# A change to a kernel

A Trainium2 kernel in raw Bass. Each change is traced through the code before it is run; then its result is given, and at the end why.

## The inputs

From the reference program:

~~~python
D_MODEL = 1024
BATCH = 1
SEQ = 512
DEPTH = 2
N_A_LAYERS = DEPTH // 2
N_B_LAYERS = DEPTH - N_A_LAYERS
CONV_KERNEL = 31
HEAD_DIM = 64
N_HEADS = D_MODEL // HEAD_DIM
DILATED_GROUPS = ((128, 1), (512, 4), (2048, 16))
N_DGROUPS = len(DILATED_GROUPS)
GROUP_WIDTH = N_HEADS * HEAD_DIM
BLOCK = 128
ROPE_THETA = 10000.0
N_EXPERT_GROUPS = 4
EXPERTS_PER_GROUP = 4
N_EXPERTS = N_EXPERT_GROUPS * EXPERTS_PER_GROUP
TOP_K_INNER = 2
D_EXPERT = D_MODEL // 2
EPS = 1e-6
kernel_name = "yoco_conformer_dilated_attn_hmoe"
_drawn_inputs = setup_inputs
def setup_inputs(seed: int = 0) -> dict:
    key = jax.random.key(seed)
    ks = jax.random.split(key, 24)
    f32 = jnp.float32
    D = D_MODEL
    def nrm(k, shape, fan_in):
        return jax.random.normal(k, shape, f32) * (fan_in ** -0.5)
    def gain(k, shape):
        return 1.0 + 0.05 * jax.random.normal(k, shape, f32)
    def bias(k, shape):
        return 0.02 * jax.random.normal(k, shape, f32)
    return {
        "x": jax.random.normal(ks[0], (BATCH, SEQ, D), f32),
        "a_norm": gain(ks[1], (N_A_LAYERS, D)),
        "a_w_in": nrm(ks[2], (N_A_LAYERS, D, 2 * D), D),
        "a_b_in": bias(ks[3], (N_A_LAYERS, 2 * D)),
        "a_w_dw": nrm(ks[4], (N_A_LAYERS, CONV_KERNEL, D), CONV_KERNEL),
        "a_b_dw": bias(ks[5], (N_A_LAYERS, D)),
        "a_ln_g": gain(ks[6], (N_A_LAYERS, D)),
        "a_ln_b": bias(ks[7], (N_A_LAYERS, D)),
        "a_w_out": nrm(ks[8], (N_A_LAYERS, D, D), D),
        "a_b_out": bias(ks[9], (N_A_LAYERS, D)),
        "kv_norm": gain(ks[10], (D,)),
        "w_kv": nrm(ks[11], (D, 2 * N_DGROUPS * GROUP_WIDTH), D),
        "b_norm": gain(ks[12], (N_B_LAYERS, D)),
        "b_w_q": nrm(ks[13], (N_B_LAYERS, D, N_DGROUPS * GROUP_WIDTH), D),
        "b_w_o": nrm(ks[14], (N_B_LAYERS, GROUP_WIDTH, D), GROUP_WIDTH),
        "ffn_norm": gain(ks[15], (DEPTH, D)),
        "router_group": nrm(ks[16], (DEPTH, D, N_EXPERT_GROUPS), D),
        "router_expert": nrm(ks[17], (DEPTH, N_EXPERT_GROUPS, D, EXPERTS_PER_GROUP), D),
        "w_gate": nrm(ks[18], (DEPTH, N_EXPERTS, D, D_EXPERT), D),
        "w_up": nrm(ks[19], (DEPTH, N_EXPERTS, D, D_EXPERT), D),
        "w_down": nrm(ks[20], (DEPTH, N_EXPERTS, D_EXPERT, D), D_EXPERT),
        "final_norm": gain(ks[21], (D,)),
    }
def setup_inputs(seed=0):
    import zlib
    import numpy as np
    out = dict(_drawn_inputs(seed))
    spreads = {}
    factors = {'kv_norm': 3.571, 'b_norm': 8.0}
    for name, (base, spread) in spreads.items():
        noise = np.random.default_rng([zlib.crc32(name.encode()), seed]).standard_normal(out[name].shape)
        drawn = base * np.exp(spread * noise) if base else spread * noise
        out[name] = __import__('jax').numpy.asarray(drawn.astype(out[name].dtype))
    for name, factor in factors.items():
        out[name] = (out[name] * factor).astype(out[name].dtype)
    return out
~~~

## The kernel

This version passes the check below. Parts that the changes do not touch are left out, as marked.

~~~python
from contextlib import ExitStack
import concourse.bass as bass
from concourse import mybir
ALU = mybir.AluOpType
ACT = mybir.ActivationFunctionType
AX = mybir.AxisListType.X
F32 = mybir.dt.float32
F32R = mybir.dt.float32r
BF16 = mybir.dt.bfloat16
U16 = mybir.dt.uint16
U32 = mybir.dt.uint32
I32 = mybir.dt.int32
P = 128
D = 1024
T = 512
NT = T // P
KT = D // P
# ... lines 18 to 20 left out
NP_HEADS = D // HEAD // 2
# ... lines 22 to 26 left out
EPS = 1e-6
# ... lines 28 to 45 left out
C_BIN, C_BDW, C_LNG, C_LNB, C_ONE, C_TAP, C_WDW = 0, 16, 48, 56, 64, 96, 192
CONV_COLS = C_WDW + len(BY_BANDS) * PH * LAGS * PH
class Steps:
# ... lines 49 to 53 left out
    def wait(self, back=0):
        self.eng.wait_ge(self.sem, self.base + self.n - back)
    def step(self, ins):
        self.mark(ins)
        self.wait()
# ... lines 59 to 68 left out
        self.before = {k: sum(per[:i]) for i, k in enumerate(keys)}
    def at(self, key, n):
        return self.before[key] + n
def build_program(nc, a):
    x, out = a["x"], a["out"]
    xn_dram = [nc.dram_tensor(f"xn_dram{l}", (T, D), F32).ap() for l in range(2)]
    y_dram = [nc.dram_tensor(f"y_dram{l}", (2 * T, D), F32).ap() for l in range(2)]
    u_dram = nc.dram_tensor("u_dram", (KT, P, T), F32).ap()
    c_dram = nc.dram_tensor("c_dram", (KT, P, T), F32).ap()
    x_dram = nc.dram_tensor("x_dram", (T, D), F32).ap()
    with ExitStack() as ctx:
# ... lines 80 to 86 left out
        X = at("X", 0, [P, NT, D])
        HT = at("HT", 16, [P, KT, T])
        HTQ = at("HTQ", 32, [P, KT, T])
        WR = at("WR", 48, [P, 6 * 4096])
        WO = at("WO", 144, [P, KT, D])
        SC = at("SC", 176, [P, 7680])
        ident = at("ident_sb", 206, [P, P])
        c16 = at("c16_sb", 206.5, [P, 3 * P], U16)
        vn = at("vn", 207.25, [P, NORM_COLS])
        ss = at("ss", 207.5, [P, NT])
# ... lines 97 to 99 left out
        spare = at("spare", 207.625, [P, 16])
        eps = spare[:, 12:13]
# ... lines 102 to 107 left out
        WOh, WOl = at("WOh", 112, [P, KT, D], F32R), at("WOl", 144, [P, KT, D], F32R)
        HTh, HTl = at("HTh", 16, [P, KT, T], F32R), at("HTl", 32, [P, KT, T], F32R)
        WBh, WBl = at("WBh", 16, [P, KT // 2, D], F32R), at("WBl", 32, [P, KT // 2, D], F32R)
# ... lines 111 to 125 left out
        PS = [ctx.enter_context(nc.psum_tensor(f"PS{b}", [P, 512], F32)) for b in range(8)]
        c16b = c16[:, :].bitcast(BF16)
        ident_b, before_b, ones_b = c16b[:, 0:P], c16b[:, P:2 * P], c16b[:, 2 * P:3 * P]
        HTf = HT[:, :, :].rearrange("p a b -> p (a b)")
        HTQf = HTQ[:, :, :].rearrange("p a b -> p (a b)")
        def cut(buf, at, *dims):
            n = 1
            for d in dims:
                n *= d
            ap = buf[:, at:at + n]
            if len(dims) == 2:
                return ap.rearrange("p (a b) -> p a b", a=dims[0])
            if len(dims) == 3:
                return ap.rearrange("p (a b c) -> p a b c", a=dims[0], b=dims[1])
            if len(dims) == 4:
                return ap.rearrange("p (a b c d) -> p a b c d", a=dims[0], b=dims[1], c=dims[2])
            return ap
        XN = {"a": cut(HTQf, 0, NT, D), "f0": cut(SC, 0, NT, D), "f1": cut(SC, 0, NT, D),
              "kv": cut(SC, 0, NT, D), "out": cut(WR, 0, NT, D)}
        w_in_sb = [cut(WR, b * 2048, KT, 2, P) for b in range(2)]
        b_out_sb = cut(WR, 3 * 4096, D)
        band = [at(f"band{b}", 108 + 18 * b, [P, PH, LAGS, P]) for b in range(2)]
        SL = at("silu_t", 96, [P, KT, T])
        HTal = at("HTal", 144, [P, KT, T], F32R)
        wih = [at(f"wih{b}", 64 + 8 * b, [P, KT, 2, P], F32R) for b in range(2)]
        wil = [at(f"wil{b}", 80 + 8 * b, [P, KT, 2, P], F32R) for b in range(2)]
        taps_sb = at("taps_sb", 160, [P, PAD + 3 * T])
        upad = taps_sb[:, 0:PAD + T]
        accv = [taps_sb[:, PAD + (b + 1) * T:PAD + (b + 2) * T] for b in range(2)]
        W_U = LAGS - 1 + TP
        uph = [cut(SC, b * PH * W_U, PH, W_U) for b in range(2)]
        o = 2 * PH * W_U
        sig = [cut(SC, o + b * T, T) for b in range(2)]
        o += 2 * T
        ug = [cut(SC, o + b * T, T) for b in range(2)]
        o += 2 * T
        yph = [cut(SC, o + b * T, T) for b in range(2)]
        o += 2 * T
        lnsq = [cut(SC, o + b * T, T) for b in range(2)]
        o += 2 * T
        onesf = cut(SC, o, P)
# ... lines 167 to 173 stand in the diff
        wu = [cut(WR, (2 + b) * 4096, KT, F) for b in range(2)]
        wd = [cut(WR, (4 + b) * 4096, FT, D) for b in range(2)]
        xg = [cut(SC, b * D, D) for b in range(2)]
        gain_row = cut(SC, 6144, D)
        sil = cut(SC, 4096, F)
        hid = cut(SC, 4608, F)
        hidT = cut(SC, 5120, FT, P)
        yst = [cut(SC, 5632 + b * D, D) for b in range(2)]
        rt = cut(SC, 7680 - KT * (EG + E), KT, EG + E)
        yg = [cut(HTf, 0, NT, D), cut(SC, 0, NT, D)]
        o = 0
        def rs(*dims, dt=F32):
            nonlocal o
            n = 1
            for d in dims:
                n *= d
            ap = cut(HTQf, o, *dims)
            o += n
            return ap.bitcast(dt) if dt != F32 else ap
        fixed = 5632
        def cs(*dims):
            nonlocal fixed
            n = 1
            for d in dims:
                n *= d
            fixed += n
            return cut(SC, fixed - n, *dims)
        lg = rs(NT, EG + E)
        RQ = NT * (EG + 1)
        gmax, gsum, gden = rs(NT, 1), rs(NT, 1), rs(NT, 1)
        gexp = rs(NT, EG)
        gsel = rs(NT, EG)
        diff, above = rs(RQ, EG, EG), rs(RQ, EG, EG)
        place = rs(RQ, EG)
        tops_in, tops = rs(2 * NT, E), rs(2 * NT)
        pick = rs(NT, 1)
        def rs16(n):
            return rs(n // 2).bitcast(BF16)
        hot_all = rs16(2 * NT * E).rearrange("p (a b) -> p a b", a=2 * NT)
        hot = [hot_all[:, k * NT:(k + 1) * NT, :].rearrange("p n (g e) -> p n g e", g=EG) for k in range(2)]
        both = rs16(NT * E).rearrange("p (a b) -> p a b", a=NT)
# ... lines 215 to 247 left out
        def ms(*dims, dt=F32):
# ... lines 249 to 253 left out
            ap = SC[:, o:o + w]
# ... lines 255 to 269 left out
        fin_g = cut(WR, 4096, D)
# ... lines 271 to 299 left out
        bout_added, mean_mm, ln_d, ln_sq, var_mm = (sem(s) for s in ("bout_added", "mean_mm", "ln_d", "ln_sq", "var_mm"))
        ln_n, silu_done, wout_mm = (sem(s) for s in ("ln_n", "silu_done", "wout_mm"))
# ... lines 302 to 350 left out
        def _(sp):
# ... lines 352 to 370 left out
            sp.dma_start(gain_row, a["ffn_norm"][0].to_broadcast([P, D])).then_inc(row_in.sem, 16)
            def moe_sp(l):
# ... lines 373 to 410 left out
                if l == 1:
                    sp.wait_ge(gate_mm[1], 2 * last + two + 1)
                    sp.dma_start(fin_g, a["final_norm"].to_broadcast([P, D])).then_inc(fin_in, 16)
# ... lines 414 to 447 left out
            sp.dma_start(gain_row, a["ffn_norm"][1].to_broadcast([P, D])).then_inc(row_in.sem, 16)
# ... lines 449 to 454 left out
        def _(pool):
            steps = Steps(pool, p_steps)
            nc.gpsimd.memset(eps, EPS).then_inc(eps_set, 1)
            for c, s in enumerate(y_free):
                nc.gpsimd.memset(spare[:, c:c + 1], 0.0).then_inc(s, 1)
            nc.gpsimd.memset(onesf, 1.0 / D).then_inc(conv_init, 1)
# ... lines 461 to 466 left out
            for n in range(NT):
                nc.gpsimd.tensor_tensor(X[:, n, :], X[:, n, :], b_out_sb, ALU.add).then_inc(bout_added, 1)
            def moe_pool(l):
# ... lines 470 to 484 left out
                def gather(b, n):
# ... lines 486 to 489 left out
                    if b > 0 or not isinstance(n, int) or n > 0:
                        nc.gpsimd.tensor_tensor(idle[:, :], ident[:, 0:1], ident[:, 0:1], ALU.mult)
                    pool.indirect_dma_start(xg[b], None, xn_dram[l], bass.IndirectOffsetOnAxis(ap=scol[b], axis=0),
                                            bounds_check=T - 1, oob_is_err=False).then_inc(gathered[l][b], 16)
                def scatter(b, n):
# ... lines 495 to 497 left out
                    nc.gpsimd.tensor_tensor(idle[:, :], ident[:, 0:1], ident[:, 0:1], ALU.mult)
# ... lines 499 to 507 left out
                def stored(n):
                    for b in range(2):
                        pool.wait_ge(y_stored[l][b], n * 16)
                    nc.gpsimd.tensor_tensor(spare[:, 7:8], ident[:, 0:1], ident[:, 0:1], ALU.mult).then_inc(y_free[l], 1)
# ... lines 512 to 532 left out
            steps.step(nc.gpsimd.memset(Vs[:, :, :, :, :], 1.0))
            steps.step(nc.gpsimd.memset(KQ[HEAD:P, :, :, :], 0.0))
            for h in range(2):
                steps.step(nc.gpsimd.memset(Kh[h][HEAD:HEAD + 1, :, :], 1.0))
            pool.wait_ge(x_spilled, NT * 16)
            steps.step(nc.gpsimd.memset(QKh[HEAD:P, :, :, :].bitcast(F32), 0.0))
            nc.gpsimd.memset(idle[:, :], 0.0).then_inc(att_init, 1)
            with pool.Fori(0, NP_HEADS) as i:
                for t in range(6):
# ... lines 542 to 545 left out
                    for h in range(2):
# ... lines 547 to 551 left out
                        nc.gpsimd.tensor_tensor(to, cos, sin, ALU.add).then_inc(rope_done, 1)
            moe_pool(1)
        @block.scalar
        def _(act):
            act.dma_start(ident[:, :], a["ident"]).then_inc(const_in, 16)
# ... lines 557 to 559 left out
            act.dma_start(b_out_sb, a["b_out"].to_broadcast([P, D])).then_inc(bout_in, 16)
            act.dma_start(rt.rearrange("p a b -> p (a b)"), a["router"][0]).then_inc(rt_in.sem, 16)
            def norm_act(k):
                def square(n):
# ... lines 564 to 567 left out
                    nc.scalar.activation(XN[k][:, n, :], X[:, n, :], ACT.Square, accum_out=ss[:, n:n + 1]).then_inc(sq_done.sem, 1)
                if k == "a":
                    act.wait_ge(eps_set, 1)
                nc.scalar.activation(spare[:, 13:14], eps, ACT.Sqrt)
                for n in range(NT):
                    square(n)
                    act.wait_ge(sq_done.sem, sq_done.at(k, n + 1))
                    nc.scalar.activation(rstd[:, n:n + 1], ss[:, n:n + 1], ACT.Sqrt, bias=eps, scale=1.0 / D).then_inc(std_ready.sem, 1)
                if k == "out":
                    return
                if k == "kv":
                    for s in range(2):
                        leading(s, 16, s, None)
                    for m, (q, kt) in enumerate(KV_ORDER):
# ... lines 582 to 587 left out
                        nc.scalar.activation(dst[:, kt, :], PS[kt][:, :], ACT.Copy, scale=vn[:, v + kt:v + kt + 1]).then_inc(ht_act.sem, 1)
                    return
                if k == "a":
                    leading_in(0)
                    for kt in range(KT):
                        act.wait_ge(xT_ready.sem, xT_ready.at(k, kt + 1))
                        nc.scalar.activation(turned(HTh[:, kt, :]), in_phases(PS[kt][:, :]), ACT.Copy,
                                             scale=vn[:, V_NORM[k] + kt:V_NORM[k] + kt + 1]).then_inc(ht_act.sem, 1)
                    return
            def leading_in(c):
# ... lines 598 to 600 left out
                nc.scalar.activation(wih[c % 2][:, :, :, :], w_in_sb[c % 2], ACT.Copy).then_inc(lead_done.sem, 1)
            act.wait_ge(const_in, 48)
            for c, s in enumerate(y_done):
                nc.scalar.activation(spare[:, 4 + c:5 + c], ident[:, 0:1], ACT.Copy).then_inc(s, 1)
            norm_act("a")
            act.wait_ge(cvec_in, 16)
            def sigmoid(c):
# ... lines 608 to 610 left out
                nc.scalar.activation(sig[c % 2], PS[2 * (c % 2) + 1][:, :], ACT.Sigmoid,
                                     bias=cv[:, C_BIN + KT + c:C_BIN + KT + c + 1]).then_inc(sig_done, 1)
# ... lines 613 to 620 left out
                there = u_dram[c].rearrange("(q c) (s t) -> s c q t", q=PH, s=PH)
                for s in range(PH):
                    act.dma_start(uph[n % 2][s * CB:(s + 1) * CB, :, LAGS - 1:], there[s]).then_inc(uph_in[n % 2], 16)
            def out_of_phases(c):
                n = BY_BANDS.index(c)
                act.wait_ge(yph_done, n + 1)
                act.dma_start(c_dram[c], yph[n % 2]).then_inc(yph_out, 16)
                act.wait_ge(yph_out, 16 * (n + 1))
                back = c_dram[c].rearrange("(r c) (q t) -> q c r t", r=PH, q=PH)
                for q in range(PH):
                    act.dma_start(HTQ[q * CB:(q + 1) * CB, c, :].rearrange("p (r t) -> p r t", r=PH), back[q]).then_inc(conv_in[n % 2], 16)
            leading_in(1)
            sigmoid(0)
            leading_in(2)
            sigmoid(1)
            into_phases(1)
            leading_in(3)
            sigmoid(2)
            leading_in(4)
            sigmoid(3)
            into_phases(3)
            leading_in(5)
            out_of_phases(1)
            sigmoid(4)
            leading_in(6)
            sigmoid(5)
            into_phases(5)
            leading_in(7)
            out_of_phases(3)
            sigmoid(6)
            into_phases(6)
            out_of_phases(5)
            sigmoid(7)
            into_phases(7)
            out_of_phases(6)
            out_of_phases(7)
            def wo_lead(c):
                if c % (KT // 2) == 0:
                    act.wait_ge(wout_in[2 * c // KT], 16)
                nc.scalar.activation(WOh[:, c, :], WO[:, c, :], ACT.Copy).then_inc(lead_done.sem, 1)
# ... lines 661 to 677 stand in the diff
                                     ACT.Silu, bias=cv[:, C_LNB + c:C_LNB + c + 1],
# ... lines 679 to 684 stand in the diff
                    act.wait_ge(turn_mm.sem, turn_mm.at(l, 2 * n + 1))
                    nc.scalar.activation(XT[l][:, 0:half, n * P:(n + 1) * P], PS[2 * n][:, :].rearrange("p (a b) -> p a b", a=half),
                                         ACT.Copy).then_inc(xt_act.sem, 1)
                def root(n):
                    act.wait_ge(x_add.sem, x_add.at(l, 2 * n + 2))
                    nc.scalar.activation(XN[k][:, n, :], X[:, n, :], ACT.Square, accum_out=ss[:, n:n + 1]).then_inc(sq_done.sem, 1)
                    act.wait_ge(sq_done.sem, sq_done.at(k, n + 1))
                    nc.scalar.activation(rstd[:, n:n + 1], ss[:, n:n + 1], ACT.Sqrt, bias=eps, scale=1.0 / D).then_inc(std_ready.sem, 1)
                def scale(n):
                    act.wait_ge(rstd_ready.sem, rstd_ready.at(l, n + 1))
                    nc.scalar.activation(XN[k][:, n, :], X[:, n, :], ACT.Copy, scale=rstd[:, n:n + 1]).then_inc(xn_scaled.sem, 1)
                nc.scalar.activation(spare[:, 13:14], eps, ACT.Sqrt)
                root(0)
                scale(0)
                for n in range(1, NT - 1):
                    copy_turned(n - 1)
                    root(n)
                    scale(n)
                copy_turned(NT - 2)
                copy_turned(NT - 1)
                root(NT - 1)
            def moe_act(l):
                rows_norm_act(l)
                act.wait_ge(gdiff.sem, gdiff.at(l, 1))
                nc.scalar.activation(gexp, gexp, ACT.Exp).then_inc(gexp_done.sem, 1)
                nc.scalar.activation(pick, pick, ACT.Exp).then_inc(gexp_done.sem, 1)
                def lead(src, dst, w_in, done, n):
                    act.wait_ge(w_in, n * 16)
                    for q in range(2):
                        kts = slice(q * KT // 2, (q + 1) * KT // 2)
                        nc.scalar.activation(dst[:, kts, :], src[:, kts, :], ACT.Copy).then_inc(done, 1)
                def gate_lead(b, n, used):
                    if used is not None:
                        act.wait_ge(gate_mm[l], used)
                    lead(wg[b], wgh, wg_in[l][b], gh_done[l], n)
                def up_lead(b, n, used):
                    if used is not None:
                        act.wait_ge(up_mm[l], used)
                    lead(wu[b], wuh, wu_in[l][b], uh_done[l], n)
                def rows_lead(b, n):
                    act.wait_ge(xgT_mm[l][b], n)
                    for q in range(2):
                        nc.scalar.activation(xgh[b][:, 4 * q:4 * q + 4, :], PS[ROW_BANKS[b][q]][:, :].rearrange("p (a b) -> p a b", a=4),
                                             ACT.Copy).then_inc(xh_done[l], 1)
# ... lines 729 to 735 left out
                def pair(i, more):
                    def silu_gate(b):
                        act.wait_ge(gate_mm[l], 2 * i + (b + 1))
                        act.wait_ge(hid_done[l], 2 * i + (b + 1))
                        nc.scalar.activation(sil, PS[0][:, :], ACT.Silu).then_inc(sil_done[l], 1)
                    def store_y(b):
                        act.wait_ge(down_mm[l], 2 * i + (b + 1))
                        act.wait_ge(y_free[l], i + 1)
                        nc.scalar.activation(yst[b][:, 0:512], PS[3][:, :], ACT.Copy)
                        nc.scalar.activation(yst[b][:, 512:1024], PS[4][:, :], ACT.Copy).then_inc(y_done[l], 1)
# ... lines 746 to 768 left out
            def leading(s, n, m, used):
# ... lines 770 to 772 left out
                nc.scalar.activation(wh[:, s, :], wraw[:, s, :], ACT.Copy).then_inc(wh_done, 1)
            norm_act("kv")
            with act.Fori(0, NP_HEADS) as i:
                def copy_leading(h):
# ... lines 777 to 783 left out
                    nc.scalar.activation(QKh[0:HEAD, 0, :, :], Qh[h][0:HEAD, :, :], ACT.Copy)
                    if h == 0:
                        act.wait_ge(rope_done, 12 * i + 10)
                        nc.scalar.activation(QKh[0:HEAD, 1, 0:2, :], Kh[h][0:HEAD, 0:2, :], ACT.Copy)
                        act.wait_ge(rope_done, 12 * i + 11)
                        nc.scalar.activation(QKh[0:HEAD, 1, 2, :], Kh[h][0:HEAD, 2, :], ACT.Copy).then_inc(hi_done, 1)
                    else:
                        nc.scalar.activation(QKh[0:HEAD, 1, :, :], Kh[h][0:HEAD, :, :], ACT.Copy).then_inc(hi_done, 1)
                for u in range(9):
                    g = u - 6
                    if g >= 0:
# ... lines 795 to 797 left out
                        nc.scalar.activation(vT[:, :], PS[2 + g % 2][:, :], ACT.Copy).then_inc(vT_done, 1)
# ... lines 799 to 803 left out
                    if g >= 0:
                        act.wait_ge(v_mm, 3 * i + (g + 1))
                        nc.scalar.activation(Vs[:, g, :, :, 0:HEAD], PS[2 + g % 2][:, :].rearrange("p (n h d) -> p n h d", n=NT, h=2),
                                             ACT.Copy).then_inc(v_done, 1)
# ... lines 808 to 813 left out
            for c in range(KT):
                nc.scalar.activation(oTh[:, c, :], oT[:, c, :], ACT.Copy).then_inc(oTh_done, 1)
            leading(0, 16 * (3 * NP_HEADS + 2), None, 9 * NP_HEADS + 1)
            for c in range(half, KT):
                m = 9 * NP_HEADS + c
                act.wait_ge(wu_raw[m % NU], 16 * (m // NU + 1))
                nc.scalar.activation(WBh[:, c - half, :], wraw[:, m % NU, :], ACT.Copy).then_inc(wh_done, 1)
# ... lines 821 to 823 left out
        def _(dve):
# ... lines 825 to 827 left out
            V.memset(spare[0:1, 15:16], 0.0).then_inc(row_done, 1)
            for c, s in enumerate(hid_done):
                V.memset(spare[:, 8 + c:9 + c], 0.0).then_inc(s, 1)
            def norm_dve(k, update=None):
                if update:
                    update(0)
                for n in range(NT):
# ... lines 835 to 838 left out
                    steps.step(V.reciprocal(rstd[:, one], rstd[:, one]))
# ... lines 840 to 869 left out
            def spread(c):
# ... lines 871 to 873 left out
                V.tensor_tensor(band[i % 2][:, :, :, :].rearrange("p q m (r c) -> p (q m r) c", r=PH),
                                cv[:, C_ONE:C_ONE + CB].rearrange("p (o c) -> p o c", o=1).to_broadcast([P, n, CB]),
                                cv[:, C_WDW + i * n:C_WDW + (i + 1) * n].rearrange("p (n o) -> p n o", o=1).to_broadcast([P, n, CB]),
                                ALU.mult)
            def gated(c):
                dve.wait_ge(sig_done, c + 1)
                if c in BY_TAPS:
                    dst, gate, u = in_phases(upad[:, PAD:]), turned(sig[c % 2]), turned(PS[2 * (c % 2)][:, :])
                else:
# ... lines 883 to 885 left out
                    dst, gate, u = ug[n % 2], sig[c % 2], PS[2 * (c % 2)][:, :]
                V.scalar_tensor_tensor(dst, u, cv[:, C_BIN + c:C_BIN + c + 1], gate, ALU.add, ALU.mult).then_inc(glu_done, 1)
            def taps(c, first, last):
                w = C_TAP + BY_TAPS.index(c) * (CONV + 1)
                for t in range(first, last):
                    tap, win = cv[:, w + t:w + t + 1], upad[:, t:t + T]
                    if t == 0:
                        dve.wait_ge(glu_done, c + 1)
                        steps.mark(V.tensor_scalar(accv[0], win, tap, cv[:, w + CONV:w + CONV + 1], ALU.mult, ALU.add))
                    elif t == 1:
                        steps.mark(V.tensor_scalar(accv[1], win, tap, None, ALU.mult))
                    else:
                        steps.wait(1)
                        steps.mark(V.scalar_tensor_tensor(accv[t % 2], win, tap, accv[t % 2], ALU.mult, ALU.add))
            def tapped(c):
                steps.wait()
                V.tensor_tensor(turned(HTQ[:, c, :]), in_phases(accv[0]), in_phases(accv[1]), ALU.add).then_inc(taps_done, 1)
                dve.wait_ge(taps_done, BY_TAPS.index(c) + 1)
            def biased(c):
# ... lines 905 to 908 left out
                V.tensor_tensor(yph[n % 2].rearrange("p (q t) -> p q t", q=PH), PS[6 + n % 2][:, :].rearrange("p (q t) -> p q t", q=PH),
                                cv[:, C_BDW + c * PH:C_BDW + (c + 1) * PH].rearrange("p (q o) -> p q o", o=1).to_broadcast([P, PH, TP]),
                                ALU.add).then_inc(yph_done, 1)
# ... lines 912 to 916 left out
            trailing_in(2)
            taps(0, 0, 10)
            gated(1)
            trailing_in(3)
            taps(0, 10, CONV)
            tapped(0)
            gated(2)
            trailing_in(4)
            taps(2, 0, 12)
            gated(3)
            biased(1)
            trailing_in(5)
            spread(5)
            taps(2, 12, CONV)
            tapped(2)
            gated(4)
            biased(3)
            trailing_in(6)
            taps(4, 0, 6)
            gated(5)
            spread(6)
            trailing_in(7)
            taps(4, 6, 10)
            gated(6)
            taps(4, 10, 20)
            biased(5)
            spread(7)
            taps(4, 20, 25)
            gated(7)
            taps(4, 25, CONV)
            tapped(4)
            biased(6)
            biased(7)
            dve.wait_ge(mean_mm, 1)
            for b in range(2):
                dve.wait_ge(conv_in[b], (len(BY_BANDS) + 1 - b) // 2 * PH * 16)
            for c in range(KT):
                V.tensor_tensor(HTQ[:, c, :], HTQ[:, c, :], PS[4][:, :], ALU.subtract).then_inc(ln_d, 1)
            def wo_trail(c):
                dve.wait_ge(lead_done.sem, lead_done.at("w_out", c + 1))
# ... lines 957 to 970 stand in the diff
                    dve.wait_ge(silu_lead, c - 1)
                    V.tensor_tensor(HTl[:, c - 2, :], SL[:, c - 2, :], HTh[:, c - 2, :].bitcast(F32), ALU.subtract).then_inc(silu_trail, 1)
            def rows_norm_dve(l, mm):
                def add(n, h):
                    dve.wait_ge(mm, 2 * n + h + 1)
                    V.tensor_tensor(X[:, n, h * 512:(h + 1) * 512], X[:, n, h * 512:(h + 1) * 512], PS[2 * n + h][:, :], ALU.add).then_inc(x_add.sem, 1)
                def copy_turned(n):
                    dve.wait_ge(turn_mm.sem, turn_mm.at(l, 2 * n + 2))
                    V.tensor_copy(XT[l][:, half:, n * P:(n + 1) * P], PS[2 * n + 1][:, :].rearrange("p (a b) -> p a b", a=half)).then_inc(xt_dve.sem, 1)
                def invert(n):
                    dve.wait_ge(std_ready.sem, std_ready.at(f"f{l}", n + 1))
                    V.reciprocal(rstd[:, n:n + 1], rstd[:, n:n + 1]).then_inc(rstd_ready.sem, 1)
                add(0, 0)
                add(0, 1)
                invert(0)
                for n in range(1, NT - 1):
                    add(n, 0)
                    add(n, 1)
                    copy_turned(n - 1)
                    invert(n)
                add(NT - 1, 0)
                copy_turned(NT - 2)
                add(NT - 1, 1)
                copy_turned(NT - 1)
                invert(NT - 1)
                dve.wait_ge(row_in.sem, row_in.at(l, 16))
                dve.wait_ge(rstd_ready.sem, rstd_ready.at(l, NT))
                V.scalar_tensor_tensor(XN[f"f{l}"][:, NT - 1, :], X[:, NT - 1, :], rstd[:, NT - 1:NT], gain_row,
                                       ALU.mult, ALU.mult).then_inc(xn_scaled.sem, 1)
            def combined(n, l):
                dve.wait_ge(x_in[n], 48 * (l + 1))
                steps.step(V.scalar_tensor_tensor(X[:, n, :], yg[0][:, n, :], wt[0][:, n, :], X[:, n, :], ALU.mult, ALU.add))
                V.scalar_tensor_tensor(X[:, n, :], yg[1][:, n, :], wt[1][:, n, :], X[:, n, :], ALU.mult, ALU.add).then_inc(x_upd.sem, 1)
                dve.wait_ge(x_upd.sem, x_upd.at(("kv", "out")[l], n + 1))
            def bc(ap, *shape):
                return ap.to_broadcast(list(shape))
            def routing_tables(l):
                dve.wait_ge(rt_in.sem, rt_in.at(l, 16))
                gain = vn[:, V_NORM[f"f{l}"]:V_NORM[f"f{l}"] + KT]
                V.tensor_tensor(rt, rt, gain.rearrange("p (a o) -> p a o", o=1).to_broadcast([P, KT, EG + E]), ALU.mult).then_inc(rt_scaled.sem, 1)
                steps.step(V.memset(ties, 0.0))
                for e in range(1, EG):
                    steps.mark(V.memset(ties[:, e, 0:e], -1e-7))
                for e in range(E):
                    steps.mark(V.memset(eidx[:, e:e + 1], float(e)))
                    steps.mark(V.memset(pos[:, 0, e:e + 1], float(e)))
                for c in range(MAXC + 1):
                    steps.mark(V.memset(limits[:, c:c + 1], float(c * P)))
                for c in range(XB):
                    steps.mark(V.memset(xcols[:, c:c + 1], float(E + c)))
                steps.mark(V.memset(ones48, 1.0))
                for q in range(2 * NT):
                    steps.mark(V.memset(what[:, q, 0:1], float(q + 1)))
# ... lines 1024 to 1028 left out
            def routing(l):
                dve.wait_ge(logit_mm.sem, logit_mm.at(l, 1))
                dve.wait_ge(rstd_ready.sem, rstd_ready.at(l, NT))
                steps.step(V.tensor_tensor(lg, PS[0][:, 0:NT * (EG + E)].rearrange("p (n e) -> p n e", n=NT),
                                           rstd.rearrange("p (n o) -> p n o", o=1).to_broadcast([P, NT, EG + E]), ALU.mult))
                lgrp, lexp = lg[:, :, 0:EG], lg[:, :, EG:EG + E]
                def spread(ap, pat, *shape, **kw):
                    return ap.rearrange(pat, **kw).to_broadcast(list(shape))
                rows = lg.rearrange("p n (r f) -> p (n r) f", f=EG)
                steps.step(V.tensor_tensor(diff, spread(rows, "p q (o f) -> p q o f", P, RQ, EG, EG, o=1),
                                           spread(rows, "p q (e o) -> p q e o", P, RQ, EG, EG, o=1), ALU.subtract))
                steps.step(V.scalar_tensor_tensor(above, diff, 3e38, spread(ties, "p (o e) f -> p o e f", P, RQ, EG, EG, o=1), ALU.mult, ALU.is_gt))
                steps.step(V.tensor_reduce(place.rearrange("p q (e o) -> p q e o", o=1), above, AX, ALU.add))
                place5 = place.rearrange("p (n r) f -> p n r f", n=NT)
                steps.step(V.tensor_scalar(gsel, place5[:, :, 0, :], 0.0, None, ALU.is_equal))
# ... lines 1044 to 1046 left out
                for k in range(2):
                    steps.mark(V.scalar_tensor_tensor(hot[k], place5[:, :, 1:, :], float(k), mine, ALU.is_equal, ALU.mult))
# ... lines 1049 to 1054 left out
                steps.step(V.tensor_tensor(over, spread(PS[1][:, NT * E:NT * E + E], "p (o e) -> p o e", P, MAXC - 1, E, o=1),
                                           spread(limits[:, 1:MAXC], "p (c o) -> p c o", P, MAXC - 1, E, o=1), ALU.is_gt))
                beat(l, "rank")
                steps.mark(V.tensor_reduce(rk, hr, AX, ALU.add))
                steps.step(V.tensor_tensor_scan(pos[:, 1:, :].rearrange(flat), ones48.rearrange(flat), over.rearrange(flat), float(E - 1), ALU.mult, ALU.add))
                steps.mark(V.tensor_tensor(ge, spread(rk, "p (k o) -> p k o", P, 2 * NT, MAXC + 1, o=1), spread(limits, "p (o c) -> p o c", P, 2 * NT, MAXC + 1, o=1), ALU.is_ge))
                steps.step(V.tensor_tensor(big, spread(hot_all, "p q (o e) -> p q o e", P, 2 * NT, MAXC, E, o=1),
                                           spread(pos, "p (o c) e -> p o c e", P, 2 * NT, MAXC, E, o=1), ALU.mult))
                beat(l, "rank")
                steps.mark(V.tensor_reduce(gadd, ge[:, :, 1:MAXC], AX, ALU.add))
                beat(l, "rank")
                steps.mark(V.tensor_tensor(inblk, ge[:, :, 0:MAXC], ge[:, :, 1:MAXC + 1], ALU.subtract))
                steps.step(V.tensor_reduce(col4, big, AX, ALU.add))
                beat(l, "rank")
                steps.mark(V.scalar_tensor_tensor(rk16, gadd, float(-P), rk, ALU.mult, ALU.add))
                steps.step(V.tensor_tensor(col4, col4, inblk, ALU.mult))
                steps.mark(V.tensor_reduce(col, col4, AX, ALU.add))
# ... lines 1072 to 1074 left out
                steps.step(V.tensor_tensor(col_hot, spread(col, "p (k o) -> p k o", P, 2 * NT, SLOTS, o=1),
# ... lines 1076 to 1079 left out
                steps.step(V.tensor_tensor(tops_in.rearrange("p (k n) e -> p k n e", k=2), hot_all.rearrange("p (k n) e -> p k n e", k=2),
                                           spread(lexp, "p (o n) e -> p o n e", P, 2, NT, E, o=1), ALU.mult))
                steps.step(V.tensor_reduce(tops, tops_in, AX, ALU.add))
# ... lines 1083 to 1085 left out
                steps.mark(V.tensor_scalar(packed_f, high, float(P), float(-P), ALU.mult, ALU.add))
                steps.mark(V.tensor_scalar(empty, high, 0.0, float(NOWHERE), ALU.is_equal, ALU.mult))
                steps.mark(V.tensor_scalar(second, high, float(NT + 1), float(-T), ALU.is_ge, ALU.mult))
                steps.wait(2)
                steps.step(V.tensor_tensor(packed_f, packed_f, low, ALU.add))
                steps.step(V.tensor_tensor(dst_f, packed_f, empty, ALU.add))
                V.tensor_tensor(scol2, dst_f[:, 0:2], second[:, 0:2], ALU.add).then_inc(src_ready.sem, 1)
                steps.mark(V.tensor_tensor(src_ids, dst_f, second, ALU.add))
                steps.mark(V.tensor_copy(slot_ids, dst_f))
                beat(l, "rows")
                steps.mark(V.tensor_scalar(nover, pos[:, MAXC - 1, E - 1:E], float(E - 1), None, ALU.subtract))
                steps.step(V.tensor_tensor(match.rearrange("p x c e -> p x (c e)"), spread(pos[:, 1:, :], "p (o c) e -> p o (c e)", P, XB, (MAXC - 1) * E, o=1),
                                           spread(xcols, "p (x o) -> p x o", P, XB, (MAXC - 1) * E, o=1), ALU.is_equal))
                beat(l, "rows")
                steps.step(V.tensor_tensor(match.rearrange("p x c e -> p x (c e)"), match.rearrange("p x c e -> p x (c e)"),
                                           spread(over, "p (o c) e -> p o (c e)", P, XB, (MAXC - 1) * E, o=1), ALU.mult))
                steps.step(V.tensor_tensor(match.rearrange("p x c e -> p (x c) e"), match.rearrange("p x c e -> p (x c) e"),
                                           spread(eidx, "p (o e) -> p o e", P, XB * (MAXC - 1), E, o=1), ALU.mult))
                beat(l, "rows")
                steps.step(V.tensor_reduce(blk_f, match.rearrange("p x c e -> p x (c e)"), AX, ALU.add))
# ... lines 1106 to 1108 left out
                for q in range(4):
                    steps.mark(V.tensor_scalar(half4[:, q:q + 1], nover, float(2 * q), None, ALU.is_gt))
                    steps.mark(V.tensor_scalar(parity[:, q:q + 1], nover, float(2 * q), None, ALU.is_equal))
                steps.wait()
                beat(l, "rows")
                steps.mark(V.tensor_reduce(gadd[:, 0:1], parity, AX, ALU.add))
                steps.step(V.tensor_reduce(nover, half4, AX, ALU.add))
                steps.mark(V.tensor_copy(two_i[:, 0:1], gadd[:, 0:1]))
                steps.step(V.tensor_tensor(gadd[:, 1:2], gadd[:, 0:1], nover, ALU.add))
                steps.mark(V.tensor_scalar(two_i[:, 1:2], gadd[:, 1:2], float(E // 2 - 1), 16.0, ALU.add, ALU.mult))
                steps.mark(V.tensor_scalar(last_i[:, 1:2], nover, float(E // 2 - 2), None, ALU.add))
                V.tensor_scalar(last_i[:, 0:1], nover, float(E // 2 - 1), None, ALU.add).then_inc(routed.sem, 1)
            def mixing_weights(l):
                dve.wait_ge(gexp_done.sem, gexp_done.at(l, 2))
                steps.mark(V.tensor_reduce(gsum, gexp, AX, ALU.add))
                steps.step(V.tensor_scalar(gden, pick, 1.0, None, ALU.add))
                steps.step(V.tensor_tensor(gsum, gsum, gden, ALU.mult))
                steps.step(V.reciprocal(wt[0], gsum))
                steps.step(V.tensor_tensor(wt[1], wt[0], pick, ALU.mult))
            def moe_dve(l):
# ... lines 1129 to 1138 left out
                def rows_trail(b, m):
                    for q in range(2):
                        dve.wait_ge(xh_done[l], 2 * m + (q + 1))
                        ins = V.tensor_tensor(xgl[b][:, 4 * q:4 * q + 4, :], PS[ROW_BANKS[b][q]][:, :].rearrange("p (a b) -> p a b", a=4),
# ... lines 1143 to 1197 left out
            with dve.Fori(0, NP_HEADS) as i:
                steps.enter(i, per)
                for t in range(6):
# ... lines 1201 to 1208 left out
                    for q in range(4):
                        s, d = 32 * (q ^ 1), 32 * q
                        ins = V.tensor_tensor(rope_ab[d:d + 32, 2 * (t % 2) + 1, :], src[s:s + 32, :], rope_t[s:s + 32, tab + 1, :], ALU.mult)
# ... lines 1212 to 1225 left out
                def maxima_row(h):
                    dve.wait_ge(row_mm, 2 * i + (h + 1))
                    steps.step(V.tensor_copy(rowt[0:1, :], PS[0][0:1, :]))
                    one = "p (o t n) -> p o n t"
                    V.tensor_tensor(Qh[h][HEAD:HEAD + 1, 0, :], PS[1][0:1, :], rowt[0:1, :], ALU.min)
                    V.tensor_tensor(Qh[h][HEAD:HEAD + 1, 1:, :].rearrange("p g (n t) -> p g n t", n=NT),
                                    PS[1][0:1, :].rearrange(one, o=1, n=NT).to_broadcast([1, NG - 1, NT, P]),
                                    rowt[0:1, :].rearrange(one, o=1, n=NT).to_broadcast([1, NG - 1, NT, P]), ALU.min).then_inc(row_done, 1)
# ... lines 1234 to 1239 left out
                for h in range(2):
# ... lines 1241 to 1243 left out
                    steps.step(V.reciprocal(inv, O[HEAD:P, :]))
# ... lines 1245 to 1263 left out
        def _(pe):
            M = nc.tensor
            def norm_pe(k):
                for n in range(NT):
                    pe.wait_ge(xn_ready.sem, xn_ready.at(k, n + 1))
                    for kt in range(KT):
                        ins = M.transpose(PS[kt][:, n * P:(n + 1) * P], XN[k][:, n, kt::KT], ident[:, :])
                        if n == NT - 1:
                            ins.then_inc(xT_ready.sem, 1)
            def project_out(l, mm, tile_ready, row_used, rows, weights):
# ... lines 1274 to 1287 left out
                def turn_rows(n, h):
                    pe.wait_ge(x_add.sem, x_add.at(l, 2 * n + h + 1))
                    for kt in range(half):
                        at = (h * half + kt) * P
                        ins = M.transpose(PS[2 * n + h][:, kt * P:(kt + 1) * P], X[:, n, at:at + P], ident[:, :])
# ... lines 1293 to 1358 left out
                    dst = PS[2 * b + s][:, :]
                    for kt in range(KT):
                        M.matmul(dst, wih[b][:, kt, s, :], HTh[:, kt, :], start=kt == 0, stop=False)
                        M.matmul(dst, wih[b][:, kt, s, :], HTal[:, kt, :], start=False, stop=False)
                        ins = M.matmul(dst, wil[b][:, kt, s, :], HTh[:, kt, :], start=False, stop=kt == KT - 1)
                ins.then_inc(u_mm, 1)
            def convolve(c):
                n = BY_BANDS.index(c)
                pe.wait_ge(uph_in[n % 2], (n // 2 + 1) * PH * 16)
                pe.wait_ge(glu_done, c + 1)
                if n >= 2:
                    pe.wait_ge(yph_done, n - 1)
                for q in range(PH):
                    for m in range(LAGS):
                        ins = M.matmul(PS[6 + n % 2][:, q * TP:(q + 1) * TP], band[n % 2][:, q, m, :], uph[n % 2][:, q, LAGS - 1 - m:LAGS - 1 - m + TP],
                                       start=m == 0, stop=m == LAGS - 1)
                ins.then_inc(conv_mm, 1)
            project_in(0)
            project_in(1)
            project_in(2)
            convolve(1)
            project_in(3)
            project_in(4)
            convolve(3)
            project_in(5)
            project_in(6)
            convolve(5)
            project_in(7)
            convolve(6)
            convolve(7)
            pe.wait_ge(conv_init, 4)
            order = (0, 1, 2, 3, 5, 4, 6, 7)
            for c in order:
                if c in BY_TAPS:
                    pe.wait_ge(taps_done, BY_TAPS.index(c) + 1)
                else:
                    n = BY_BANDS.index(c)
                    pe.wait_ge(conv_in[n % 2], (n // 2 + 1) * PH * 16)
                ins = M.matmul(PS[4][:, :], onesf, HTQ[:, c, :], start=c == order[0], stop=c == order[-1])
# ... lines 1398 to 1405 stand in the diff
                for n in beats[l, stage]:
                    pe.wait_ge(v_steps, n)
                    for _ in range(3):
                        M.matmul(PS[7][:, 0:3 * P], ident_b, c16b[:, 0:3 * P], start=True, stop=True)
            def moe_pe(l):
                pe.wait_ge(both_ready.sem, both_ready.at(l, 1))
                for n in range(NT + 1):
                    for m in range(min(n + 1, NT)):
                        ins = M.matmul(PS[1][:, n * E:(n + 1) * E], before_b if m == n else ones_b, both[:, m, :],
                                       start=m == 0, stop=m == min(n, NT - 1))
                ins.then_inc(rank_mm.sem, 1)
                keep_busy(l, "rank")
                pe.wait_ge(hot_ready.sem, hot_ready.at(l, 1))
                for k in range(2 * NT):
                    ins = M.matmul(PS[2][:, 0:2 * SLOTS], rk_hot[:, k, :], col_what[:, k, :, :].rearrange("p s c -> p (s c)"),
                                   start=k == 0, stop=k == 2 * NT - 1)
                ins.then_inc(slots_mm.sem, 1)
                keep_busy(l, "rows")
                pe.wait_ge(routed.sem, routed.at(l, 1))
                two = pe.value_load(two_i[0:1, 0:1], min_val=0, max_val=1)
                last = pe.value_load(last_i[0:1, 0:1], min_val=E // 2 - 1, max_val=(E + XB) // 2 - 1)
                def transpose_rows(b, n):
                    pe.wait_ge(gathered[l][b], n * 16)
                    for kt in range(KT):
                        ins = M.transpose(PS[ROW_BANKS[b][kt // 4]][:, (kt % 4) * P:(kt % 4 + 1) * P], xg[b][:, kt::KT], ident[:, :])
                    ins.then_inc(xgT_mm[l][b], 1)
                for b in range(2):
                    transpose_rows(b, 1)
                def project(dst, b, m, hi, lo, ready):
                    for kt in range(KT):
                        if kt % (KT // 2) == 0:
                            pe.wait_ge(ready, 2 * m + (kt // (KT // 2) + 1))
                        M.matmul(dst, xgh[b][:, kt, :], hi[:, kt, :], start=kt == 0, stop=False)
                        M.matmul(dst, xgh[b][:, kt, :], lo[:, kt, :], start=False, stop=False)
                        ins = M.matmul(dst, xgl[b][:, kt, :], hi[:, kt, :], start=False, stop=kt == KT - 1)
                    return ins
                def pair(i, more):
                    def gate(b):
                        if b == 1:
# ... lines 1445 to 1459 left out
                    def transpose_hidden(b):
                        pe.wait_ge(hid_done[l], 2 * i + (b + 2))
                        for ft in range(FT):
                            ins = M.transpose(PS[2][:, ft * P:(ft + 1) * P], hid[:, ft::FT], ident[:, :])
# ... lines 1464 to 1501 left out
            with pe.Fori(0, NP_HEADS) as i:
# ... lines 1503 to 1541 left out
                def turn(g):
                    pe.wait_ge(vT_done, 3 * i + (g + 1))
                    for n in range(NT):
                        ins = M.transpose(PS[2 + g % 2][:, n * P:(n + 1) * P], vT[:, tile_of(g, n)], ident[:, :])
                    ins.then_inc(v_mm, 1)
                def lay_mask(bank, blocks):
                    if len(set(blocks)) == 1:
                        M.matmul(PS[bank][:, :], ident_b, masks_b[:, blocks[0]:blocks[0] + 1, :].to_broadcast([P, 4, P]), start=True, stop=False)
                    else:
                        for j, m in enumerate(blocks):
                            M.matmul(PS[bank][:, j * P:(j + 1) * P], ident_b, masks_b[:, m, :], start=j == 0, stop=False)
# ... lines 1553 to 1572 left out
                def max_rows(h):
# ... lines 1574 to 1576 left out
                    for n in range(NT):
                        M.transpose(PS[0][0:1, n * P:(n + 1) * P], NM[:, n:n + 1], ident[:, :])
                    for n in range(NT):
                        ins = M.transpose(PS[1][0:1, n::NT], NM[:, NT + n:NT + n + 1], ident[:, :])
# ... lines 1581 to 1642 left out
def constants():
    import numpy as np
    i, j = np.arange(P)[:, None], np.arange(P)[None, :]
    ident = np.eye(P, dtype=np.float32)
    c16 = bf16_bits(np.concatenate([ident, (i < j).astype(np.float32), np.ones((P, P), np.float32)], 1))
# ... lines 1648 to 1660 left out
    return {"ident": ident, "c16": c16, "masks": masks, "rope": np.ascontiguousarray(rope, np.float32)}
def lay_out(i):
# ... lines 1663 to 1680 left out
    a["ffn_norm"] = f["ffn_norm"].reshape(2, 1, D)
# ... lines 1682 to 1684 left out
    a["w_out"] = f["a_w_out"][0].reshape(KT, P, D)
    a["b_out"] = f["a_b_out"][0].reshape(1, D)
# ... lines 1687 to 1689 left out
    a["w_o"] = f["b_w_o"][0].reshape(KT, P, D)
    a["router"] = asc(cat([f["router_group"], f["router_expert"].transpose(0, 2, 1, 3).reshape(2, D, E)], 2)
# ... lines 1692 to 1694 left out
    a["final_norm"] = f["final_norm"].reshape(1, D)
    return a
def kernel(**inputs):
# ... lines 1698 to 1703 left out
    aps["out"] = nc.dram_tensor("out", (1, T, D), F32, kind="ExternalOutput").ap()
# ... lines 1705 to 1707 left out
~~~

## The check

Each version is built for the chip and then run in the instruction-level simulator with its race detector on. The run must end, and the outputs must be finite and agree with the reference within bounds. A version can fail by a data race, a semaphore race, a deadlock, NaN or inf, wrong values, a read of memory that it has not written, or a refusal by the build. The simulator fills memory that was never written with NaN and refuses most reads of bytes that still belong to an earlier tile.

## Change 1, to the kernel above

~~~diff
--- before.py
+++ after.py
@@ -167,7 +167,8 @@
         o += P
         cv = cut(SC, o, CONV_COLS)
         o += CONV_COLS
-        lnstd = cut(SC, o, T)
+        lnrow = cut(SC, o, T)
+        lndiag = sig[0].rearrange("p (n j) -> p n j", n=NT)
         o += T
         assert o <= 7680 - KT * (EG + E)
         wg = [cut(WR, b * 4096, KT, F) for b in range(2)]
@@ -661,17 +662,18 @@
             act.wait_ge(bout_added, NT)
             for c in range(KT // 2):
                 wo_lead(c)
+            nc.scalar.activation(spare[:, 13:14], eps, ACT.Sqrt)
             for c in range(KT):
                 act.wait_ge(ln_d, c + 1)
                 if c >= 2:
                     act.wait_ge(var_mm, c - 1)
                 nc.scalar.activation(lnsq[c % 2], HTQ[:, c, :], ACT.Square).then_inc(ln_sq, 1)
             wo_lead(4)
-            wo_lead(5)
-            act.wait_ge(ln_d, KT + 1)
-            nc.scalar.activation(lnstd, lnstd, ACT.Sqrt).then_inc(ln_sq, 1)
-            wo_lead(6)
-            wo_lead(7)
+            act.wait_ge(var_mm, KT)
+            nc.scalar.activation(ss[:, :], PS[5][:, 0:NT], ACT.Sqrt, bias=eps).then_inc(ln_sq, 1)
+            nc.scalar.activation(spare[:, 14:15], eps, ACT.Silu)
+            act.wait_ge(var_mm, KT + 2)
+            nc.scalar.activation(lnrow, PS[6][:, :], ACT.Copy).then_inc(ln_sq, 1)
             for c in range(KT):
                 act.wait_ge(ln_n, c + 1)
                 nc.scalar.activation(SL[:, c, :].rearrange("p (t s) -> p s t", s=PH), HTQ[:, c, :].rearrange("p (s t) -> p s t", s=PH),
@@ -679,6 +681,8 @@
                                      scale=cv[:, C_LNG + c:C_LNG + c + 1]).then_inc(silu_done, 1)
                 act.wait_ge(silu_done, c + 1)
                 nc.scalar.activation(HTh[:, c, :], SL[:, c, :], ACT.Copy).then_inc(silu_lead, 1)
+                if c < 3:
+                    wo_lead(5 + c)
             def rows_norm_act(l):
                 k = f"f{l}"
                 def copy_turned(n):
@@ -957,14 +961,16 @@
                 steps.mark(V.tensor_tensor(WOl[:, c, :], WO[:, c, :], WOh[:, c, :].bitcast(F32), ALU.subtract))
             for c in range(KT // 2):
                 wo_trail(c)
-            dve.wait_ge(var_mm, KT)
-            V.tensor_scalar(lnstd, PS[5][:, :], EPS, None, ALU.add).then_inc(ln_d, 1)
             dve.wait_ge(ln_sq, KT + 1)
-            steps.step(V.reciprocal(lnstd, lnstd))
-            dve.wait_ge(ln_d, KT)
+            steps.step(V.reciprocal(ss[:, :], ss[:, :]))
+            V.scalar_tensor_tensor(lndiag, ident[:, :].rearrange("p (o j) -> p o j", o=1).to_broadcast([P, NT, P]), float(D),
+                                   ss[:, :].rearrange("p (n o) -> p n o", o=1).to_broadcast([P, NT, P]), ALU.mult, ALU.mult).then_inc(ln_d, 1)
+            dve.wait_ge(var_mm, KT + 1)
             for c in range(KT + 2):
+                if c == 1:
+                    dve.wait_ge(ln_sq, KT + 2)
                 if c < KT:
-                    V.tensor_tensor(HTQ[:, c, :], HTQ[:, c, :], lnstd, ALU.mult).then_inc(ln_n, 1)
+                    V.tensor_tensor(HTQ[:, c, :], HTQ[:, c, :], lnrow if c else PS[4][:, :], ALU.mult).then_inc(ln_n, 1)
                 if c >= 2:
                     if c - 2 >= KT // 2:
                         wo_trail(c - 2)
@@ -1398,8 +1404,13 @@
             ins.then_inc(mean_mm, 1)
             for c in range(KT):
                 pe.wait_ge(ln_sq, c + 1)
-                M.matmul(PS[5][:, :], onesf, lnsq[c % 2], start=c == 0, stop=c == KT - 1).then_inc(var_mm, 1)
+                for n in range(NT):
+                    ins = M.matmul(PS[5][:, n:n + 1], lnsq[c % 2][:, n * P:(n + 1) * P], onesf[:, 0:1],
+                                   start=c == 0 and n == 0, stop=c == KT - 1 and n == NT - 1)
+                ins.then_inc(var_mm, 1)
             pe.wait_ge(ln_d, KT + 1)
+            for bank in (4, 6):
+                M.matmul(PS[bank][:, :], onesf, lndiag.rearrange("p n j -> p (n j)"), start=True, stop=True).then_inc(var_mm, 1)
             project_out(0, wout_mm, lambda c: pe.wait_ge(silu_trail, c + 1), lambda ins: None,
                         lambda c, tok: (HTh[:, c, tok], HTl[:, c, tok]), lambda c, cols: (WOh[:, c, cols], WOl[:, c, cols]))
             def keep_busy(l, stage):
~~~

### Trace

1. The diff, in order.
 - SC views: `lnstd` becomes `lnrow` at the same offset. `lndiag` is a [P, NT, P] view of `sig[0]`.
 - ACT: a Sqrt warm-up into spare[13], then the squares unchanged. Next come a Sqrt of PS[5][:, 0:NT] into `ss` (ln_sq), a Silu warm-up into spare[14], and a copy of PS[6] into `lnrow` (ln_sq). `wo_lead` 5..7 move into the silu loop.
 - DVE: a reciprocal of `ss`, then `lndiag` = ident·D·ss (ln_d). It waits on var_mm KT+1 and ln_sq KT+2. The multiply for c=0 reads PS[4].
 - PE: 4 one-column matmuls per c into PS[5], then two matmuls into PS[4] and PS[6], with two more var_mm increments.

2. Layout. `band` starts 18 KiB apart, so PH·LAGS·128·4 bytes = 18432 and PH·LAGS = 36. C_BDW to C_LNG is 32 columns = KT·PH, so PH=4, LAGS=9, TP=128. W_U=136, so uph fills SC 0..1088, sig 1088..2112, ug to 3136, yph to 4160, lnsq to 5184, onesf to 5312. CONV_COLS = 192+5·4·9·4 = 912, so cv ends at 6224 and `lnrow` is 6224..6736. The assert bound is 7520. `lndiag` is 1088..1600, exactly 512 = NT·P elements.

3. Is `sig[0]` still live when `lndiag` is written? Its last writer is `sigmoid(6)`, and its last reader is `gated(6)` on DVE after sig_done 7. That read signals glu_done, which PE takes in `convolve(6)`. DVE then waits conv_mm-derived and mean_mm work before `lndiag`. `sigmoid(7)` uses sig[1]. Closed.

4. Variance arithmetic. `M.matmul(PS[5][:, n:n + 1], lnsq[c % 2][:, n*P:(n+1)*P], onesf[:, 0:1])` gives out[p, n] = sum over channels of lnsq[k, nP+p]/D, so each token sits on its own partition. That is K=128, 128 output partitions, one column, with both operands F32.
 Do the four columns keep their sums with start only at c=0, n=0? The Trainium skill's PSUM page says first_mm clears the bits of the whole bank over the quadrants written, and a later matmul without it overwrites where the bit is clear and adds where it is set. At c=0, n=0 the bank is cleared and column 0 written. n=1..3 find clear bits and overwrite. At c=1 all four bits are set and all add. c=7 is the same. By that page, a start at each n of c=0 would not have been harmless: it would clear the bits of the earlier columns, and c=1 would then overwrite them instead of adding; here it does not arise. Correct.

5. Does lnsq[c%2] get overwritten early? ACT for c=2 waits var_mm 1, which is attached to the fourth matmul of c=0. The TensorE page states that matmuls complete in program order, so all four have read. For c=7, var_mm 6 covers c=5. Closed.

6. Semaphore counts. ln_sq: squares 1..8, `ss` 9, `lnrow` 10, all from ACT. ln_d: subtractions 1..8, `lndiag` 9, all from DVE. var_mm: 1..8, bank 4 gives 9, bank 6 gives 10, all from PE. Each has a single incrementing engine. Waits: ACT var_mm 8, DVE ln_sq 9, PE ln_d 9, DVE var_mm 9, ACT var_mm 10, DVE ln_sq 10 before c=1. The chain is squares → PE 8 → ACT ss → DVE lndiag → PE 9, 10 → ACT lnrow → DVE. There is no cycle.

7. Three waits vanish. The DVE var_mm KT wait is covered by ln_sq 9, since ACT itself waited var_mm 8. The ln_d KT+1 wait on ACT guarded the old in-place `lnstd` and no longer has an object. The DVE wait on ln_d KT guarded HTQ's read after write on the same engine, and the VectorE page warns that DRAIN does not make this safe. Is it still guarded? var_mm 9 can only appear after PE passed `pe.wait_ge(ln_d, KT + 1)`, so all eight subtractions have finished. Guarded transitively.

8. `ss` chain: ACT writes, ln_sq 9, DVE reciprocal under `steps.step` (which waits), then scalar_tensor_tensor reads. Earlier ACT use of `ss` in norm "a" finished long before, through std_ready, DVE and xT_ready. The next writer is `root(0)`, which waits x_add 2 from DVE, later in that queue than `lndiag`. The number of steps marks stays at one, so later step totals are unchanged.

9. Values. lndiag[p,n,j] = ident[p,j]·1024·rstd. onesf is 1/1024 and contracts p, leaving rstd[nP+j] on every partition. 1024 is a power of two, so that scaling loses nothing. Eps moved from a DVE add to the Sqrt bias; `bias=eps` holds EPS and ACT waited eps_set at norm "a". Column order in HTQ may be by phase, yet lnsq, the diagonal and the multiply all index the same columns. Correct.

10. Banks. PS[4]: PE rewrites it after ln_d 9, so the DVE mean subtractions are done. DVE reads it at c=0 after var_mm 9, while PE writes bank 6. PS[6]: last held convolve(7) (n=4), read by `biased(7)` on DVE before the ln_d increments. ACT reads it after var_mm 10. PS[5]: ACT's read finishes before ln_sq 9, hence before ln_d 9.
 Can project_out overwrite 4 or 6 early? It waits silu_trail 1, which DVE issues at c=2, after ln_n 1 has fed ACT and after the ln_sq 10 wait at c=1. Both reads are over. The multiply at c=0 has one PSUM input, which the PSUM page allows.

11. `lnrow` against `gain_row` (6144..7168): the two overlap. The SP wait before that DMA is in left-out lines. The old `lnstd` lived there until the last multiply, signalled by ln_n 8, and `lnrow` ends at the same multiply. XN["f0"] overlaps `lndiag`; its writer ACT waits x_add, far after PE consumed it.

12. wo_lead order. ACT now does 4 before `ss`, then 5, 6, 7 after silu c=0, 1, 2, so lead_done still rises in c order. DVE needs lead 5 (wo_trail(4)) at c=6, then 6, 7, 8 at c=7, 8, 9. ACT c=2 needs only ln_n 3, given at the head of DVE's c=2. DVE at c=2 needs silu_lead 1, before any moved lead. No cycle. WOh in 112..144 is written later than before, yet project_out for c≥5 still follows silu_trail c+1, which sits behind wo_trail(c).

13. spare[14] is in range (16 columns). The printed users are 0.., 4.., 7, 8.., 12, 13, 15, so nobody reads 14. The ident operand reached DVE well after const_in, through ACT's sigmoid signals. The broadcasts all give [P, 4, 128], everything starts at partition 0, and the output is SBUF.

14. Forecast: no fault emerges. The riskiest new access is the c=0 multiply reading PS[4] and the freshly subtracted HTQ without a direct ln_d wait. `dve.wait_ge(var_mm, KT + 1)`, behind PE's wait on ln_d KT+1, closes it. A small doubt stays over unprinted lines, the gain_row wait among them.

Verdict before the run: it passes the check (chance of passing: 88 in 100).

### Result

The version passed the check. It also gave the right result on a Trainium2 chip.

## Why change 1 passed

A near version failed with a data race:

~~~text
PsumBankConflict: PSUM bank conflict (core 0): Activation READ(PS4) and the earlier DVE READ(PS4) both use PSUM bank 4, partitions 0-31, and nothing orders them: the earlier instruction is DVE instruction #157 and engine Activation is only synchronized with DVE instructions through #156.
Prior Instruction I-2394 : DVE TensorTensor wait:S[var_mm]>=9 out=[dt.float32@HTQ_51_set:[[4096, 128], [1, 512]]] in=[dt.float32@HTQ_51_set:[[4096, 128], [1, 512]], dt.float32@PS4_set:[[512, 128], [1, 512]]] op=AluOpType.mult  update:S[ln_n]++1
[cut]
~~~

From that version to this one:

~~~diff
--- before.py
+++ after.py
@@ -673,6 +673,6 @@
             nc.scalar.activation(ss[:, :], PS[5][:, 0:NT], ACT.Sqrt, bias=eps).then_inc(ln_sq, 1)
             nc.scalar.activation(spare[:, 14:15], eps, ACT.Silu)
-            act.wait_ge(var_mm, KT + 1)
-            nc.scalar.activation(lnrow, PS[4][:, :], ACT.Copy).then_inc(ln_sq, 1)
+            act.wait_ge(var_mm, KT + 2)
+            nc.scalar.activation(lnrow, PS[6][:, :], ACT.Copy).then_inc(ln_sq, 1)
             for c in range(KT):
                 act.wait_ge(ln_n, c + 1)
@@ -1410,5 +1410,6 @@
                 ins.then_inc(var_mm, 1)
             pe.wait_ge(ln_d, KT + 1)
-            M.matmul(PS[4][:, :], onesf, lndiag.rearrange("p n j -> p (n j)"), start=True, stop=True).then_inc(var_mm, 1)
+            for bank in (4, 6):
+                M.matmul(PS[bank][:, :], onesf, lndiag.rearrange("p n j -> p (n j)"), start=True, stop=True).then_inc(var_mm, 1)
             project_out(0, wout_mm, lambda c: pe.wait_ge(silu_trail, c + 1), lambda ins: None,
                         lambda c, tok: (HTh[:, c, tok], HTl[:, c, tok]), lambda c, cols: (WOh[:, c, cols], WOl[:, c, cols]))
~~~

The place most likely to break is the broadcast row `1/std`, which ACT and DVE both read from PSUM. DVE multiplies by `PS[4][:, :]` at c=0 after `var_mm` 9. ACT copies a row into `lnrow` and has no wait on that multiply before the copy; its first `ln_n` wait comes after it. What keeps this right is `for bank in (4, 6):` with `act.wait_ge(var_mm, KT + 2)` and the copy from `PS[6][:, :]`: PE writes the row twice, and each engine reads its own bank.

The near version wrote only bank 4, and ACT waited `var_mm` KT+1 = 9, the same count as DVE. Its message names Activation READ(PS4) against DVE #157, the TensorTensor multiply that updates `ln_n`. ACT was synchronized only through #156, likely the `lndiag` write, reached through PE's wait on `ln_d` 9.

The deciding rule is in the Trainium skill's page on PSUM and in the message: two engines in one bank and quadrant at once collide, reads against reads included. On the chip that page measured error 1004 and mostly wrong data for colliding readers. Bank 6 is free by then: `biased(7)` is its last printed reader, earlier in DVE's queue than the `ln_d` increments.

The trace in hindsight. The forecast was right. Step 10 carried the decisive fact: DVE reads bank 4, ACT reads bank 6. It checked each bank against PE's writes but never named two simultaneous reads of one bank as the hazard, and step 14 ranked the lost `ln_d` wait as the riskiest instead. That wait is indeed covered through PE and `var_mm` 9. Step 10's account of when `project_out` starts and step 11's `gain_row` overlap rested partly on left-out lines; the pass leaves no fault reported there in the simulator, and the chip result was right.

To carry over. When a change lets ACT and DVE both read a matmul result from PSUM, check for an order between the two reads or for separate banks, since a shared wait on the producer orders neither reader against the other.
